# A change to a kernel

A Trainium2 kernel in raw Bass for eight cores. Each change is traced through the code before it is run; then its result is given, and at the end why.

## The inputs

From the reference program:

~~~python
D_MODEL = 1024
BATCH = 8
SEQ = 2048
DEPTH = 1
DEC_BATCH = 128
DEC_SEQ = 8
PAST_LEN = 16384
PAGE_SIZE = 128
D_MIX = D_MODEL
D_REC = D_MIX // 2
D_CONV = D_MIX - D_REC
H_REC = 4
DK = D_REC // H_REC
DV = D_REC // H_REC
CONV_W = 3
D_FF = 4 * D_MODEL
CHUNK = 64
N_MOD = 6
N_IN = 4 * D_REC + 3 * D_CONV
SPLITS = (D_REC, 2 * D_REC, 3 * D_REC, 4 * D_REC,
          4 * D_REC + D_CONV, 4 * D_REC + 2 * D_CONV)
EPS = 1e-6
kernel_name = "hymba_hgrn2_shortconv_adaln_step"
def setup_inputs(seed: int = 0) -> dict:
    key = jax.random.key(seed)
    ks = jax.random.split(key, 16)
    f32 = jnp.float32
    nrm = lambda k, shp, s: jax.random.normal(k, shp, f32) * s
    return {
        "x_prompt": nrm(ks[0], (BATCH, SEQ, D_MODEL), 1.0),
        "x_sample": nrm(ks[1], (DEC_BATCH, DEC_SEQ, D_MODEL), 1.0),
        "state_rec": nrm(ks[2], (DEPTH, DEC_BATCH, H_REC, DK, DV), 1.0),
        "state_conv": nrm(ks[3], (DEPTH, DEC_BATCH, CONV_W - 1, D_CONV), 1.0),
        "c_prompt": nrm(ks[4], (BATCH, D_MODEL), 1.0),
        "c_sample": nrm(ks[5], (DEC_BATCH, D_MODEL), 1.0),
        "lower_bounds": nrm(ks[6], (DEPTH + 1, D_REC), 0.1),
        "w_ada": nrm(ks[7], (DEPTH, D_MODEL, N_MOD * D_MODEL), 0.5 * D_MODEL ** -0.5),
        "b_ada": nrm(ks[8], (DEPTH, N_MOD * D_MODEL), 0.02),
        "w_in": nrm(ks[9], (DEPTH, D_MODEL, N_IN), D_MODEL ** -0.5),
        "w_conv": nrm(ks[10], (DEPTH, CONV_W, D_CONV), CONV_W ** -0.5),
        "g_onorm": 1.0 + nrm(ks[11], (DEPTH, D_REC), 0.02),
        "w_out": nrm(ks[12], (DEPTH, D_MIX, D_MODEL), D_MIX ** -0.5),
        "w_up": nrm(ks[13], (DEPTH, D_MODEL, D_FF), D_MODEL ** -0.5),
        "w_down": nrm(ks[14], (DEPTH, D_FF, D_MODEL), D_FF ** -0.5),
        "g_final": 1.0 + nrm(ks[15], (D_MODEL,), 0.02),
    }
~~~

## The kernel

This version passes the check below. Parts that the changes do not touch are left out, as marked.

~~~python
import heapq
import math
from contextlib import ExitStack
import numpy as np
import concourse.bass as bass
import concourse.mybir as mybir
from concourse.ap import AP
from concourse.bass_utils import run_bass_kernel_spmd
F32 = mybir.dt.float32
BF16 = mybir.dt.bfloat16
ALU = mybir.AluOpType
AF = mybir.ActivationFunctionType
# ... lines 13 to 16 left out
ENGS = ["pe", "act", "dve", "pool", "sp"]
class Buf:
    __slots__ = ("name", "w", "r", "rng", "group", "ov", "dram")
    def __init__(self, name, rng=None, group=None):
# ... lines 21 to 24 left out
        self.group = group
# ... lines 26 to 28 left out
                 "signal", "cnt", "snap", "wn", "vbs", "__dict__")
class Prog:
    DMA_BW = 330.0
    HW_SHARE = 0.15
    SWDGE_DEPTH = 6
    LAT = {"pe": 200.0, "act": 180.0, "dve": 180.0, "pool": 200.0, "sp": 60.0}
    PE_SLACK = 300.0
    DMA_SLACK = 4000.0
# ... lines 37 to 43 stand in the diff
        self.bufs = {}
        self.chans = {}
        self.base = 0
        self.swdge = []
        self.tenants = []
        self.vb_of = {}
    def bank(self, cls):
        k = len(self.tenants)
        name = "%s~%d" % (cls, k)
        self.bufs[name] = Buf(name)
        self.tenants.append((cls, name))
        self.vb_of[name] = k
        return k, name
    def buf(self, name, rng=None, group=None):
        assert name not in self.bufs, name
        x = self.bufs[name] = Buf(name, rng, group)
        return x
# ... lines 61 to 65 left out
    def overlaps(self, x):
        if x.ov is None:
            x.ov = []
            if x.rng is not None:
                for y in self.bufs.values():
                    if y is not x and y.rng is not None and y.rng[0] < x.rng[1] and x.rng[0] < y.rng[1]:
                        if x.group is None or x.group != y.group:
                            x.ov.append(y)
        return x.ov
    def op(self, eng, fn, r=(), w=(), cost=100.0, dma=None, prio=None):
        o = Op()
        o.eng, o.fn, o.cost, o.dma = eng, fn, cost, dma
# ... lines 78 to 116 left out
    def schedule(self):
        ops = self.ops
# ... lines 119 to 142 left out
        def room(o):
            for v in o.vbs:
                if home[v] is None:
# ... lines 146 to 148 left out
                    spare = len(idle) - sum(max(0, min(lo - count[k], len(turn[k]))) for k, (lo, hi) in self.CAPS.items() if k != c)
# ... lines 150 to 161 left out
        S = {"seq": 0, "tq": 0.0, "win": 0, "wbusy": 0.0, "cold": True}
# ... lines 163 to 175 left out
        def advance(to):
            while S["tq"] < to - 1e-9:
# ... lines 178 to 181 left out
                step = min(min(queue[k][0][1] / v for k, v in r.items()), to - S["tq"])
# ... lines 183 to 185 left out
                for k in r:
                    if queue[k][0][1] <= 1e-6:
                        o, _ = queue[k].pop(0)
# ... lines 189 to 257 left out
        while True:
# ... lines 259 to 264 left out
            t, _, kind, o = heapq.heappop(ev)
# ... lines 266 to 292 left out
    def emit(self, plan):
# ... lines 294 to 348 left out
        with ExitStack() as es:
# ... lines 350 to 376 left out
            def _(t):
                run("pe", t)
            @block.scalar
            def _(t):
                run("act", t)
            @block.vector
            def _(t):
                run("dve", t)
            @block.gpsimd
            def _(t):
                run("pool", t)
            @block.sync
            def _(t):
# ... lines 390 to 397 left out
def assemble(plan):
    nc = bass.Bass("TRN2", target_bir_lowering=False)
    def din(name, shape):
        return nc.dram_tensor(name, shape, F32, kind="ExternalInput").ap()
    def dout(name, shape):
        return nc.dram_tensor(name, shape, F32, kind="ExternalOutput").ap()
# ... lines 404 to 408 left out
    gfin_d = din("g_final", [1024]); cF_d = din("constF", [128, NCF]); cB_d = din("constB", [128, NCD])
    yp_d = dout("yp", [2048, 1024]); ys_d = dout("ys", [128, 1024]); recp_d = dout("recp", [128, 512])
    convp_d = dout("convp", [128, 4, 2]); recs_d = dout("recs", [16, 128, 512]); convs_d = dout("convs", [128, 4, 32])
    x1_d = nc.dram_tensor("x1", [17, 128, 1024], F32, kind="Internal").ap()
    gate_d = nc.dram_tensor("gates", [17, 2048], F32, kind="Internal").ap()
    kv_d = nc.dram_tensor("kvs", [2, 128, 512], BF16, kind="Internal").ap()
    P = Prog(nc)
    es = ExitStack()
    es.enter_context(nc.allow_non_contiguous_dma(reason="small one-time strided vector loads / state rows"))
    def mm(specs, r, w, prio=None):
        specs = list(specs)
        def fn(e):
            ins = None
            for (o_, l_, r_, st, sp_) in specs:
                ins = e.matmul(o_, lhsT=l_, rhs=r_, start=st, stop=sp_, skip_group_check=True)
            return ins
        c = sum(max(nfree(s[2]) * 0.4167 + 2.5, 25.0) for s in specs)
        return P.op("pe", fn, r, w, c, prio=prio)
    def tr(specs, r, w, prio=None):
        specs = list(specs)
        def fn(e):
            ins = None
            for (o_, i_, id_) in specs:
                ins = e.transpose(out=o_, in_=i_, identity=id_)
            return ins
        return P.op("pe", fn, r, w, 56.0 * len(specs), prio=prio)
    def act(out, in_, func, r, w, scale=None, bias=None, accum=None, prio=None):
        kw = {}
        c = 70.0 + nfree(in_) * 0.84
        if scale is not None:
            kw["scale"] = scale
            c += 0 if isinstance(scale, float) else 93
        if bias is not None:
            kw["bias"] = bias
            c += 0 if isinstance(bias, float) else 93
        if accum is not None:
            kw["accum_out"] = accum
            c += 93
        return P.op("act", lambda e: e.activation(out=out, in_=in_, func=func, **kw), r, w, c, prio=prio)
# ... lines 448 to 450 left out
    def tt(eng, out, in0, in1, op, r, w, prio=None, mode=1.0):
        return P.op(eng, lambda e: e.tensor_tensor(out=out, in0=in0, in1=in1, op=op), r, w, vec_cost(eng, out, mode), prio=prio)
    def ts(eng, out, in0, s1, s2, op0, op1, r, w, prio=None, mode=2.0):
        if op1 is None:
            f = lambda e: e.tensor_scalar(out=out, in0=in0, scalar1=s1, scalar2=None, op0=op0)
        else:
            f = lambda e: e.tensor_scalar(out=out, in0=in0, scalar1=s1, scalar2=s2, op0=op0, op1=op1)
        return P.op(eng, f, r, w, vec_cost(eng, out, mode), prio=prio)
    def stt(out, in0, scalar, in1, op0, op1, r, w, prio=None):
        return P.op("dve", lambda e: e.scalar_tensor_tensor(out=out, in0=in0, scalar=scalar, in1=in1, op0=op0, op1=op1),
                    r, w, vec_cost("dve", out, 1.0) + 45.0, prio=prio)
    def scan(out, d0, d1, r, w, prio=None):
        return P.op("dve", lambda e: e.tensor_tensor_scan(out=out, data0=d0, data1=d1, initial=0.0, op0=ALU.mult, op1=ALU.add),
                    r, w, vec_cost("dve", out, 0.5), prio=prio)
    def copy(eng, out, in_, r, w, prio=None):
        if eng == "act":
            return act(out, in_, AF.Copy, r, w, prio=prio)
        return P.op(eng, lambda e: e.tensor_copy(out=out, in_=in_), r, w, vec_cost(eng, out, 1.0), prio=prio)
    def memset(eng, ap, val, w):
        return P.op(eng, lambda e: e.memset(ap, val), [], w, 200.0)
    def dma(eng, out, in_, r, w, nbytes, prio=None, after=()):
        c = {"pool": 1000.0, "sp": 600.0, "act": 100.0}[eng]
# ... lines 473 to 479 stand in the diff
        n = 1
        for d in shape[1:]:
            n *= d
        size = n * (4 if dt == F32 else 2)
        size = (size + 31) // 32 * 32
        if offset is None:
            offset = at["p"]
            at["p"] += size
        t = nc.alloc_sbuf_tensor_at(name, shape, dt, offset=SB0 + offset)
        return t, (offset, offset + size)
    def one(name, shape, dt=F32, offset=None):
        t, rg = place(name, shape, dt, offset)
        P.buf(name, rg)
        return t
    SB0 = (nc.sbuf_base + 63) // 64 * 64
    SBN = nc.sbuf_usable_end - SB0
    class Ring:
        def __init__(self, name, n, shape, dt=F32, offset=None):
            self.t, self.names, self.i = [], [], 0
            for k in range(n):
                t, rg = place("%s%d" % (name, k), shape, dt, offset)
                if offset is not None:
                    offset = rg[1]
                P.buf("%s%d" % (name, k), rg)
                self.t.append(t)
                self.names.append("%s%d" % (name, k))
            self.end = rg[1]
        def take(self):
            k = self.i % len(self.t)
            self.i += 1
            return self.t[k], self.names[k]
    win, win_n = [], []
    for j in range(7):
        t, rg = place("win%d" % j, [128, 8, 512], BF16)
        P.buf("win%d" % j, rg); win.append(t); win_n.append("win%d" % j)
    wout, wout_n = [], []
# ... lines 516 to 525 stand in the diff
    qdR = Ring("qd", 4, [128, 512], BF16)
    nkR = Ring("nk", 4, [128, 512], BF16)
    k0 = at["p"]
    ktR = Ring("kt", 3, [128, 512], BF16)
    vtR = Ring("vt", 4, [128, 512], BF16)
    sgR = Ring("sg", 4, [128, 512])
    mix = []
    def mix_slot(i, offset=None):
        t, rg = place("mix%d" % i, [128, 8, 256], BF16, offset)
        for j in range(8):
            P.buf("mix%d_%d" % (i, j), (rg[0] + j * 512, rg[0] + (j + 1) * 512))
        mix.append(t)
    m0 = a0 + 32768
# ... lines 539 to 543 left out
    ubR = Ring("ub", 2, [128, 2, 260])
    bgr = one("bgr", [128, 512], BF16, offset=at["p"])
    ucar = one("ucar", [128, 4, 32]); uco = one("uco", [128, 4, 32])
    ucR = Ring("uc", 2, [128, 4, 2])
    decR = Ring("dec", 3, [128, 4, 4])
    shl = one("shl", [128, 8, 2], BF16); cfe = one("cfe", [128, 8]); ecf = one("ecf", [128, 4])
    lbv = one("lbv", [128, 4]); oml = one("oml", [128, 4]); lnoml = one("lnoml", [128, 4])
    vecT = one("vecT", [128, 72]); scT = one("scT", [128, 8, 17], BF16)
# ... lines 552 to 560 stand in the diff
    WX = Ring("WX", 4, [128, 512], F32, offset=u0 + 16384)
    nT = [one("nT%d" % i, [128, 8, 256], BF16, offset=u0 + 4096 * i) for i in range(2)]
    E2R = Ring("E2_", 2, [128, 512], F32, offset=u0 + 12288)
    qd2R = Ring("qx", 2, [128, 512], BF16, offset=8 * 8192 + 4096)
    nk2R = Ring("nx", 2, [128, 512], BF16, offset=8 * 8192 + 6144)
    St, St_n = [], []
# ... lines 567 to 574 stand in the diff
    WR = Ring("W", 9, [128, 512])
    class View(Ring):
        def __init__(self, items):
            self.t, self.names, self.i = [x[0] for x in items], [x[1] for x in items], 0
    wall = list(zip(WR.t, WR.names)) + list(zip(WX.t, WX.names))
    NBR = View(wall[0:2]); WT = View(wall[2:5]); WF = View(wall[5:9]); ER = View(wall[9:13])
# ... lines 581 to 596 stand in the diff
    mix_slot(2, at["p"])
    cin = one("cin", [128, 8, 17], F32, offset=at["p"]); ctmp = one("ctmp", [128, 8, 17], F32, offset=at["p"] + 544)
    gfin_b = one("gfin_b", [128, 1024])
    md0 = at["p"]
    modT = one("modT", [128, 32, 17])
    kmS = one("kmS", [128, 512], BF16, offset=md0)
    cF = one("cF", [128, NCF]); selb = one("selb", [128, 2], BF16); cb0 = at["p"]
    cB = one("cB", [128, NCB_], BF16)
    kS = one("kS", [128, 512], BF16, offset=cb0 + 2 * CS64); vS = one("vS", [128, 512], BF16, offset=cb0 + 2 * CS8)
# ... lines 606 to 608 left out
    ident = cB[:, CI:CI + 128]; onesb = cB[:, CO:CO + 128]
    badaT = vecT[:, 0:48]; lbT = vecT[:, 48:56].rearrange("p (r h) -> p r h", h=4)
    wcT = vecT[:, 56:68].rearrange("p (j c) -> p j c", c=4); gon = vecT[:, 68:72]
    PSB = {n_: nc.alloc_psum_tensor(n_, [128, 512], F32) for n_ in Prog.BANKS}
    class Banks:
        def __init__(self, cls):
            self.cls = cls
        def take(self):
            k, n = P.bank(self.cls)
            return PSB[plan[0][k] if plan else "B0"], n
    GA, MR, NR, UR, OR, DR, PR, GB, YB = (Banks(c) for c in "GMNUODPXY")
    MB2 = 1024 * 512 * 4
    ada_slot = {}
    flat = lambda t: t[:].rearrange("p k n -> p (k n)")
    def load_ada(j):
        t, n = (ada0R if j < 4 else adaR).take()
        ada_slot[j] = (t, n)
        dma("pool", flat(t), wada_d[j], [], [n], MB2)
    def load_in(j):
        dma("pool", flat(win[j]), win_d[j], [], [win_n[j]], MB2)
    def load_states():
        for q in range(2):
            dma("pool", flat(St[q]), srec_d[:, q * 4096:(q + 1) * 4096], [], [St_n[q]], MB2)
    def load_out(j):
# ... lines 633 to 640 stand in the diff
    dma("sp", cF[:], cF_d[:, :], [], ["cF"], 128 * 4 * NCF)
    dma("sp", vecT[:], vec_d[:, :], [], ["vecT"], 128 * 288)
    memset("pool", cB[:, CO:CO + 128], 1.0, ["cBm"])
    for c0, n in ((CS64, 64), (CS8, 8)):
        memset("pool", cB[:, c0:c0 + 512], 1.0, ["cBm"])
        memset("pool", cB[:, c0:c0 + 512].rearrange("p (c t) -> p c t", t=n)[:, :, 0:1], 0.0, ["cBm"])
    act(ctmp[:], cin[:], AF.Exp, ["cin"], ["ctmp"], scale=-1.0)
    act(ctmp[:], ctmp[:], AF.Ln, ["ctmp"], ["ctmp"], bias=1.0)
    act(ctmp[:], ctmp[:], AF.Exp, ["ctmp"], ["ctmp"], scale=-1.0)
    tt("dve", scT[:], cin[:], ctmp[:], ALU.mult, ["cin", "ctmp"], ["scT"])
    tt("dve", lbv[:], lbT[:, 1, :], lbT[:, 0, :], ALU.subtract, ["vecT"], ["lbv"])
    act(oml[:], lbv[:], AF.Exp, ["lbv"], ["oml"])
    act(oml[:], oml[:], AF.Ln, ["oml"], ["oml"], bias=1.0)
    tt("dve", lnoml[:], lbv[:], oml[:], ALU.subtract, ["lbv", "oml"], ["lnoml"])
    act(lbv[:], oml[:], AF.Exp, ["oml"], ["lbv"], scale=-1.0)
    ts("dve", oml[:], lbv[:], -1.0, 1.0, ALU.mult, ALU.add, ["lbv"], ["oml"])
    ts("dve", gon, gon, math.sqrt(128.0), None, ALU.mult, None, ["vecT"], ["vecT"])
    mod_bank = {}
    def mod_block(bi, first, j0, out_j0):
        if first:
            mod_bank[0] = DR.take()
        bank, bn = mod_bank[0]
        t, n = ada_slot[bi]
        c0 = 0 if first else 68
        for cj in range(4):
            col = c0 + cj * 17
            mm([(bank[:, col:col + 17], t[:, k, cj * 128:(cj + 1) * 128], scT[:, k, :], k == 0, k == 7) for k in range(8)],
               [n, "scT"], [bn])
        if not first:
            tt("dve", modT[:, out_j0:out_j0 + 8, :], bank[:, 0:136].rearrange("p (a b) -> p a b", b=17),
# ... lines 671 to 673 left out
    def gate_half(bi, g, half, gt, gt_n):
        t, n = ada_slot[bi]
        bank, bn = DR.take()
        mm([(bank[0:17, :], scT[:, k, :], t[:, k, :], k == 0, k == 7) for k in range(8)], [n, "scT"], [bn])
        c0 = half * 512
        tt("dve", gt[0:17, c0:c0 + 512], bank[0:17, :], gt[0:17, c0:c0 + 512], ALU.add, [bn, gt_n], [gt_n])
    def gates(g, after=()):
# ... lines 681 to 686 left out
    def gates_wide(sample):
# ... lines 688 to 693 left out
        for half in range(2):
# ... lines 695 to 701 left out
            mm(specs, [n, "scT", "selb", "bgr"] + ([exn] if sample else []), [bn])
            copy("act", G[:, half * 512:(half + 1) * 512], bank[:, :], [bn], [gn])
    def bias_rows():
        (b_, bn), (c_, cn) = WT.take(), WT.take()
        dma("sp", b_[0:4, :], bg4_d[:, :], [], [bn], 4 * 2048)
        copy("dve", selb[0:4, :], cF[0:4, 2:4], ["cF"], ["selb"])
        copy("dve", bgr[0:4, :], b_[0:4, :], [bn], ["bgr"])
        tt("dve", c_[0:4, :], b_[0:4, :], bgr[0:4, :], ALU.subtract, [bn, "bgr"], [cn])
        ts("dve", b_[0:4, :], bgr[0:4, :], cF[0:4, 0:1], None, ALU.mult, None, ["bgr", "cF", cn], [bn])
        stt(bgr[0:4, :], c_[0:4, :], cF[0:4, 1:2], b_[0:4, :], ALU.mult, ALU.add, [cn, bn, "cF"], ["bgr"])
    def load_gates(g, sample=True, prompt=True):
        gd = gate_d[:, g * 1024:(g + 1) * 1024]
        if prompt:
            dma("sp", Gp[:], gd[0:1, :].to_broadcast([128, 1024]), ["gated%d" % g], ["Gp"], 128 * 4096)
        if sample:
            dma("sp", Gs[:], AP(gate_d.tensor, 2048 + g * 1024, [[2048, 16], [0, 8], [1, 1024]]), ["gated%d" % g], ["Gs"], 128 * 4096)
    def rstd(src, src_n, junk, junk_n):
        s_, sn = stR.take()
        act(junk, src, AF.Square, [src_n], [junk_n, sn], accum=s_[:])
# ... lines 721 to 723 left out
    def fetch(src_d, rdeps, ring=None, eng="act"):
        x, xn = (ring or xnR).take()
        dma(eng, x[:], src_d, rdeps, [xn], 128 * 4096)
        return x, xn
    def normed(src_d, rdeps, buf=None):
        x, xn = buf or fetch(src_d, rdeps)
        nb, nbn = NBR.take()
        nbv = nb[:].bitcast(BF16)
# ... lines 732 to 743 stand in the diff
            scb = AP(modT, (j_sc + 4 * jh) * 17 + 1, [[544, 128], [17, 4], [1, 16], [0, 8]])
            shb = AP(modT, (j_sh + 4 * jh) * 17 + 1, [[544, 128], [17, 4], [1, 16], [0, 8]])
            tt("dve", tmv, trv, scb, ALU.mult, [Mn, "modT%d" % (j_sc // 8)], [Wn])
            tt("dve", hv, tmv, shb, ALU.add, [Wn, "modT%d" % (j_sh // 8)], [dst_n])
    def norm1(kind, ti, eng="act"):
        hi = (0, 2, 1)[hcnt[0]] if hcnt[0] < 3 else (hcnt[0] + 1) % 2
        h, hn = hT[hi], "hT%d" % hi
        hcnt[0] += 1
        if kind == "s":
            nbv, nbn = normed(xs_d[:, :], [])
            sample_mod(nbv, nbn, h, hn, 0, 0, 8)
            return h, hn
        nbs = [normed(None, None, fetch(xp_d[(ti * 2 + b) * 128:(ti * 2 + b + 1) * 128, :], [], None, eng)) for b in range(2)]
        for jh in range(2):
            M, Mn = NR.take()
            Mb = M[:, :].bitcast(BF16)
            for b in range(2):
                tr([(Mb[:, j * 256 + b * 128:j * 256 + (b + 1) * 128], nbs[b][0][:, (jh * 4 + j) * 128:(jh * 4 + j + 1) * 128], ident)
                    for j in range(4)], [nbs[b][1], "cB"], [Mn])
            for j in range(4):
                jj = jh * 4 + j
                ts("dve", h[:, jj, :], Mb[:, j * 256:(j + 1) * 256], modT[:, 8 + jj, 0:1], modT[:, jj, 0:1], ALU.mult, ALU.add,
                   [Mn, "modT0", "modT1"], [hn], mode=1.0)
# ... lines 767 to 769 left out
    def norm_first(ti):
# ... lines 771 to 773 left out
        for jh in range(2):
            M, Mn = NR.take()
            Mb = M[:, :].bitcast(BF16)
# ... lines 777 to 795 left out
        bank, bn = DR.take()
# ... lines 797 to 803 left out
    state = {"T": None, "dec": None, "uc": None, "mixi": 0}
    def proj(h, hn, blk, heads, TT):
        bank, bn = GA.take()
# ... lines 807 to 810 left out
    def mixer_tile(kind, ti, last, h, hn, xblk, mark=()):
# ... lines 812 to 858 left out
        for b in range(NB):
            bank, bn = GA.take()
            mm([(bank[:, :], h[:, k, b * 128:(b + 1) * 128], win[2][:, k, :], k == 0, k == 7) for k in range(8)], [win_n[2], hn], [bn])
            v_, vn = (vt2R if third else vtR).take()
            copy("dve" if first else "act", v_[:], bank[:, :], [bn], [vn])
            vt.append((v_, vn))
        yield "V"
        for g, heads in enumerate(groups):
            bank, bn = proj(h, hn, 0, heads, TT)
            q_, qn = (qd2R if third else qdR).take()
            tt("dve", q_[:], bank[:, :], Eg[g][0][:], ALU.mult, [bn, Eg[g][1]], [qn])
# ... lines 870 to 877 left out
        for g, heads in enumerate(groups):
            bank, bn = proj(h, hn, 3, heads, TT)
            A_, an = WF.take()
            act(A_[:], bank[:, :], AF.Exp, [bn], [an], scale=-1.0)
            act(A_[:], A_[:], AF.Ln, [an], [an], bias=1.0)
            act(A_[:], A_[:], AF.Exp, [an], [an], scale=-1.0)
            s_, sn = (sg2R if third else sgR).take()
            for i, hd in enumerate(heads):
                stt(s_[:, i * TT:(i + 1) * TT], bank[:, i * TT:(i + 1) * TT], gon[:, hd:hd + 1], A_[:, i * TT:(i + 1) * TT], ALU.mult, ALU.mult,
# ... lines 887 to 893 stand in the diff
        for b in range(NB):
            t0 = b * 128
            v_, vn = vt[b]
            M, Mn = MR.take()
            Mb = M[:, :].bitcast(BF16)
            tr([(Mb[:, hd * 128:(hd + 1) * 128], hv(nk, hd, t0, t0 + 128), ident) for hd in range(4)], dn(nk) + ["cB"], [Mn])
            k_, kn = ktR.take()
            copy("act", k_[:], Mb[:, 0:512], [Mn], [kn])
            M, Mn = MR.take()
            mm([(M[:, hd * 128:(hd + 1) * 128], hv(nk, hd, t0, t0 + 128), hv(qd, hd, t0, t0 + 128), True, True) for hd in range(4)],
               dn(nk) + dn(qd), [Mn])
            sm, smn = smR.take()
            tt("dve", sm[:].rearrange("p (h t) -> p h t", t=128), M[:, :].rearrange("p (h t) -> p h t", t=128),
               nmask.unsqueeze(1).to_broadcast([128, 4, 128]), ALU.mult, [Mn, "cBm"], [smn])
            O, On = OR.take()
            mm([(O[:, hd * 128:(hd + 1) * 128], v_[:, hd * 128:(hd + 1) * 128], sm[:, hd * 128:(hd + 1) * 128], hd == 0, False) for hd in range(4)],
               [vn, smn], [On])
            def inter(ci, sb, sbn):
                mm([(O[:, hd * 128 + ci * C:hd * 128 + (ci + 1) * C], sb[:, hd * 128:(hd + 1) * 128],
# ... lines 913 to 916 left out
            if kind == "p":
                for ci in range(NCB):
                    c = b * NCB + ci
                    U, Un = UR.take()
                    mm([(U[:, hd * 128:(hd + 1) * 128], k_[64 * ci:64 * ci + 64, hd * 128:(hd + 1) * 128],
# ... lines 922 to 942 left out
            M, Mn = MR.take()
            mm([(M[:, :], onesb, sq[:], True, True)], [sqn, "cB"], [Mn])
            R_, rn = WT.take()
            act(R_[:], M[:, :], AF.Ln, [Mn], [rn], bias=128.0 * EPS)
            act(R_[:], R_[:], AF.Exp, [rn], [rn], scale=-0.5)
            tt("dve", R_[:], O[:, :], R_[:], ALU.mult, [On, rn], [rn])
            for g, heads in enumerate(groups):
                h0 = heads[0]
                tt("dve" if last else "pool", mx[:, h0:h0 + NH, t0:t0 + 128], R_[:, h0 * 128:(h0 + NH) * 128].rearrange("p (h t) -> p h t", t=128),
                   sg[g][0][:].rearrange("p (h t) -> p h t", t=TT)[:, :, t0:t0 + 128], ALU.mult, [rn, sg[g][1]], [mxn[hd] for hd in heads])
        yield "R"
        if kind == "p":
            uc, ucn = ucR.take()
        css, ys = [], []
        for g, ccs in enumerate(groups):
            bC, nC = proj(h, hn, 5, ccs, TT)
            cs, csn = ER.take()
            copy("act", cs[:], bC[:, :], [nC], [csn])
            css.append((cs, csn))
        yield "C"
        for g, ccs in enumerate(groups):
            cs, csn = css[g]
            bH, nH = proj(h, hn, 6, ccs, TT)
            ub, ubn = ubR.take()
            y, yn = WF.take()
            ys.append((y, yn))
            if kind == "p":
                uv = ub[:, :, 0:258]
                if state["uc"] is None:
                    memset("pool", uv[:, :, 0:2], 0.0, [ubn])
                else:
# ... lines 974 to 983 stand in the diff
                    for j in (1, 2):
                        stt(yi, uv[:, i, j:j + 256], wcT[:, j, cc:cc + 1], yi, ALU.mult, ALU.add, [ubn, "vecT", yn], [yn])
            else:
                for i, cc in enumerate(ccs):
                    if i > 0 and i % 2 == 0:
                        ub, ubn = ubR.take()
                    uf = ub[:].rearrange("p a b -> p (a b)")
                    uv = uf[:, (i % 2) * 160:(i % 2) * 160 + 160].rearrange("p (s t) -> p s t", t=10)
                    w8 = lambda t: t.rearrange("p (s t) -> p s t", t=8)
                    copy("pool", uv[:, :, 0:2], ucar[:, cc, :].rearrange("p (s j) -> p s j", j=2), ["ucar"], [ubn])
                    tt("dve", uv[:, :, 2:10], w8(cs[:, i * 128:(i + 1) * 128]), w8(bH[:, i * 128:(i + 1) * 128]), ALU.mult, [csn, nH], [ubn])
                    copy("pool", uco[:, cc, :].rearrange("p (s j) -> p s j", j=2), uv[:, :, 8:10], [ubn], ["uco"])
                    yv = w8(y[:, i * 128:(i + 1) * 128])
                    act(yv, uv[:, :, 0:8], AF.Copy, [ubn, "vecT"], [yn], scale=wcT[:, 0, cc:cc + 1])
                    for j in (1, 2):
                        stt(yv, uv[:, :, j:j + 8], wcT[:, j, cc:cc + 1], yv, ALU.mult, ALU.add, [ubn, "vecT", yn], [yn])
        if kind == "p":
            state["uc"] = (uc, ucn)
        yield "H"
        for g, ccs in enumerate(groups):
            y, yn = ys[g]
            bB, nB = proj(h, hn, 4, ccs, TT)
            tt("dve", mx[:, 4 + ccs[0]:4 + ccs[0] + NH, 0:TT], bB[:, :].rearrange("p (c t) -> p c t", t=TT),
# ... lines 1007 to 1013 stand in the diff
            tt("pool", y[:].rearrange("p (h v) -> p h v", v=128), Tp[:].rearrange("p (h v) -> p h v", v=128),
               dp[:, :, cp:cp + 1].to_broadcast([128, 4, 128]), ALU.mult, [tpn, dpn], [yn])
            dma("sp", recp_d[:, :], y[:], [yn], ["recp"], 262144)
        G, gn = (Gp, "Gp") if kind == "p" else (Gs, "Gs")
        for b in range(NB):
            xr, xrn = xrR.take()
            src = xp_d[(ti * 2 + b) * 128:(ti * 2 + b + 1) * 128, :] if kind == "p" else xs_d[:, :]
            dma("sp", xr[:], src, [], [xrn], 128 * 4096, after=mark)
            for dh in range(2):
                bank, bn = PR.take()
                mm([(bank[:, :], mx[:, j, b * 128:(b + 1) * 128], wout[dh][:, j, :], j == 0, j == 7) for j in range(8)], mxn + [wout_n[dh], gn], [bn])
                W, Wn = WT.take()
                sl = slice(dh * 512, (dh + 1) * 512)
# ... lines 1027 to 1054 stand in the diff
        S, Sn = SR.take()
        dma("sp", S[:], srec_d[:, ci * 512:(ci + 1) * 512], [], [Sn], 262144)
        ts("dve", kmS[:], kS[:], cF[:, CR8 + ci:CR8 + ci + 1], None, ALU.mult, None, ["kS", "cF"], ["kmS", "modT0", "modT1"], mode=1.0)
        U, Un = YB.take()
        mm([(U[:, hd * 128:(hd + 1) * 128], kmS[:, hd * 128:(hd + 1) * 128], vS[:, hd * 128:(hd + 1) * 128], True, True)
            for hd in range(4)], ["kmS", "vS"], [Un])
        tt("dve", S[:], S[:], U[:, :], ALU.subtract, [Sn, Un], [Sn])
        tt("pool", v3(S), v3(S), decS.t[0][:, :, ci:ci + 1].to_broadcast([128, 4, 128]), ALU.mult, [Sn, "decs0"], [Sn])
        dma("sp", recs_d[ci], S[:], [Sn], ["recs%d" % ci], 262144)
    def down(blocks, first):
        banks = {}
        xr = {}
        for s, blk in enumerate(blocks):
            xr[s] = xrR.take()
# ... lines 1069 to 1075 stand in the diff
            G, gn = (Gs, "Gs") if blocks[s] == SAMPLE else (Gp, "Gp")
            W, Wn = WB.take()
            sl = slice(dh * 512, (dh + 1) * 512)
            x, xn = xr[s]
            tt("dve", W[:], bank[:, :], G[:, sl], ALU.mult, [bn, gn], [Wn])
            tt("pool", x[:, sl], x[:, sl], W[:], ALU.add, [xn, Wn], [xn])
        def final(s):
            x, xn = xr[s]
            W, Wn = WB.take()
            s_, sn = rstd(x[:], xn, W[:].bitcast(BF16), Wn)
            stt(x[:], x[:], s_[:], gfin_b[:], ALU.mult, ALU.mult, [xn, sn, "gfin_b"], [xn])
            blk = blocks[s]
            dst = ys_d[:, :] if blk == SAMPLE else yp_d[blk * 128:(blk + 1) * 128, :]
            dma("sp", dst, x[:], [xn], ["y%d" % blk], 128 * 4096)
        def finish(s):
            x, xn = xr[s]
            sums = []
            pieces = [(0, 512, "pool"), (512, 768, "dve"), (768, 1024, "dve")]
            for c0, c1, eng in pieces:
# ... lines 1095 to 1101 stand in the diff
                tt("dve", W[:, 0:c1 - c0], bank[:, 0:c1 - c0], Gp[:, c0:c1], ALU.mult, [bn, "Gp"], [Wn])
                tt(eng, x[:, c0:c1], x[:, c0:c1], W[:, 0:c1 - c0], ALU.add, [xn, Wn], [xn])
                s_, sn = stR.take()
                act(W[:].bitcast(BF16)[:, 0:c1 - c0], x[:, c0:c1], AF.Square, [xn], [Wn, sn], accum=s_[:])
                sums.append((s_, sn))
                if c1 < 1024:
                    tt("pool", x[:, c0:c1], x[:, c0:c1], gfin_b[:, c0:c1], ALU.mult, [xn, "gfin_b"], [xn])
            (a_, an), (b_, bn), (s_, sn) = sums
            tt("dve", a_[:], a_[:], b_[:], ALU.add, [an, bn], [an])
            ts("dve", a_[:], a_[:], 1.0 / 1024, EPS, ALU.mult, ALU.add, [an], [an])
            act(s_[:], s_[:], AF.Ln, [sn, an], [sn], scale=1.0 / 1024, bias=a_[:])
            act(s_[:], s_[:], AF.Exp, [sn], [sn], scale=-0.5)
            blk = blocks[s]
            rows = yp_d[blk * 128:(blk + 1) * 128, :]
            y, yn = xnR.take()
            stt(y[:, 768:1024], x[:, 768:1024], s_[:], gfin_b[:, 768:1024], ALU.mult, ALU.mult, [xn, sn, "gfin_b"], [yn])
            ts("dve", y[:, 512:768], x[:, 512:768], s_[:], None, ALU.mult, None, [xn, sn], [yn])
            z, zn = xnR.take()
            act(z[:, 0:512], x[:, 0:512], AF.Copy, [xn, sn], [zn], scale=s_[:])
            dma("act", rows[:, 0:512], z[:, 0:512], [zn], ["y%da" % blk], 128 * 2048)
            dma("sp", rows[:, 512:1024], y[:, 512:1024], [yn], ["y%db" % blk], 128 * 2048)
        if first:
            for dh in range(2):
                for s in range(len(blocks)):
                    banks[(s, dh)] = GB.take()
                for a in range(4):
                    for s in range(len(blocks)):
                        part(s, dh, a)
                for s in range(len(blocks)):
                    evac(s, dh)
            for s in range(len(blocks)):
                final(s)
        else:
            for s in range(len(blocks)):
                if blocks[s] == 15:
                    finish(s)
                    continue
                for dh in range(2):
                    banks[(s, dh)] = GB.take()
                    for a in range(4):
                        part(s, dh, a)
                    evac(s, dh)
                final(s)
    def keep():
        dma("sp", kS[:], kv_d[0], ["kvd0"], ["kS"], 131072)
        dma("sp", vS[:], kv_d[1], ["kvd1"], ["vS"], 131072)
        states.extend(range(16))
    SAMPLE = 16
    states = []
    tiles = [("p", 0), ("p", 1), ("p", 2), ("p", 3), ("s", 0), ("p", 4), ("p", 5), ("p", 6), ("p", 7)]
    hs = {}
    bgroups = [[SAMPLE, 0, 1], [2, 3, 4], [5, 6, 7], [8, 9, 10], [11, 12, 13], [14, 15]]
    late = []
    def gen(n_):
        kind, ti = tiles[n_]
        return mixer_tile(kind, ti, kind == "p" and ti == 7, hs[n_][0], hs[n_][1], SAMPLE if kind == "s" else ti * 2, late if n_ < 3 else ())
    load_first(0)
    load_ada(2); load_ada(3)
    load_in(1)
    load_first(1)
    load_ada(0); load_ada(1)
    load_in(2)
    for n_ in range(2):
        hs[n_] = norm_first(n_)
# ... lines 1166 to 1168 left out
    def steps(ns, names):
        for step in names:
            for n_ in ns:
                assert next(gs[n_]) == step
    for n_ in range(2):
        mod_first(n_, False)
# ... lines 1175 to 1178 left out
    for n_ in range(2):
        mod_first(n_, True)
    steps((0, 1), "FV")
    hs[2] = norm1(*tiles[2], eng="pool")
    for j in (0, 3, 5, 6, 4):
        load_in(j)
    gs.append(gen(2))
# ... lines 1186 to 1188 left out
    late.append([o for o in P.ops if o.eng == "pe"][-1])
# ... lines 1190 to 1196 left out
    hs[3] = norm1(*tiles[3])
    steps((2,), "CHB")
    gates_wide(True)
    dma("sp", ucar[:].rearrange("p c t -> p (c t)"), scv_d[:, :], [], ["ucar"], 128 * 512, after=late)
    for g_ in gs:
        for _ in g_:
# ... lines 1203 to 1207 left out
    for n_ in range(3, len(tiles)):
        if n_ + 1 < len(tiles):
            hs[n_ + 1] = norm1(*tiles[n_ + 1])
        for step in gen(n_):
            if n_ == 3 and step == "F":
                late_mod(0)
                load_ada(8); load_ada(9)
            if n_ == 3 and step == "G":
                late_mod(1)
                load_ada(10); load_ada(11)
# ... lines 1218 to 1243 stand in the diff
        es.close()
        return P.schedule()
    P.emit(plan)
    es.close()
    return nc
def _consts():
    cf = np.zeros((128, NCF), np.float32)
# ... lines 1251 to 1264 left out
def kernel(x_prompt, x_sample, state_rec, state_conv, c_prompt, c_sample, lower_bounds, w_ada, b_ada,
# ... lines 1266 to 1273 left out
    blk = lambda w: np.ascontiguousarray(f(w).reshape(8, 128, -1, 512).transpose(2, 1, 0, 3).reshape(-1, 128, 4096))
    wdn = f(w_down)[0].reshape(4, 8, 128, 2, 512).transpose(3, 0, 2, 1, 4).reshape(8, 128, 4096)
# ... lines 1276 to 1300 left out
~~~

## The check

Each version is built for the chip and then run in the instruction-level simulator with its race detector on. The run must end, and the outputs must be finite and agree with the reference within bounds. A version can fail by a data race, a semaphore race, a deadlock, NaN or inf, wrong values, a read of memory that it has not written, or a refusal by the build. The simulator fills memory that was never written with NaN and refuses most reads of bytes that still belong to an earlier tile. The race detector takes semaphore waits and drains, with what follows from them, as order. Queue order serves between TensorE's matmuls and transposes, except in the row-tile case below; on another engine it does not order a compute instruction's write after an earlier compute instruction's read, whatever the distance. It also counts as data races, when nothing orders them, two engines on one PSUM bank and 32-partition quadrant, reads included; two matmuls from different row tiles of one tiling mode into one bank and quadrant; and two Pool instructions in which different Q7 cores both read or both write the same 16 partitions, the cores being counted from each operand's start partition. A wait on an engine's compute instruction covers its earlier compute instructions. Most reads of SBUF or PSUM bytes last written under another tensor's name are refused, padding included.

## Change 1, to the kernel above

~~~diff
--- before.py
+++ after.py
@@ -37,7 +37,7 @@
     POOL_SLACK = 3000.0
     BANKS = ["B%d" % i for i in range(8)]
     CAPS = {"G": (2, 4), "M": (1, 2), "N": (0, 1), "U": (2, 3), "O": (1, 2), "D": (0, 1), "P": (0, 2), "X": (0, 8), "Y": (0, 1)}
-    FIFO = "PXU"
+    FIFO = "PXUN"
     def __init__(self, nc):
         self.nc = nc
         self.ops = []
@@ -473,7 +473,6 @@
         o = P.op(eng, lambda e: e.dma_start(out=out, in_=in_), r, w, c, dma=float(nbytes), prio=prio)
         o.preds += [(d, True) for d in after]
         return o
-    UPORD = (1, 2, 0, 3, 5, 6, 4, 7)
     at = {"p": 0}
     top = {"m": 0}
     def place(name, shape, dt=F32, offset=None):
@@ -516,10 +515,6 @@
     for j in range(2):
         t, rg = place("wout%d" % j, [128, 8, 512], BF16)
         P.buf("wout%d" % j, rg); wout.append(t); wout_n.append("wout%d" % j)
-    wup, wup_n = [], []
-    for j in range(8):
-        t, rg = place("wup%d" % j, [128, 8, 512], BF16, offset=j * 8192)
-        P.buf("wup%d" % j, rg); wup.append(t); wup_n.append("wup%d" % j)
     a0 = at["p"]
     hT = [one("hT%d" % i, [128, 8, 256], BF16) for i in range(2)]
     hT.append(one("hT2", [128, 8, 256], BF16, offset=8 * 8192))
@@ -552,9 +547,8 @@
     at["p"] = max(at["p"], a0 + 7 * 8192)
     ada0R = Ring("adaf", 4, [128, 8, 512], BF16, offset=k0)
     uT, _ = place("uT", [128, 32, 384], BF16, offset=a0)
-    for i, fc in enumerate([4 * b + i for b in UPORD for i in range(4)]):
-        P.buf("uT%d" % fc, (a0 + i * 768, a0 + (i + 1) * 768))
-    upos = {fc: i for i, fc in enumerate([4 * b + i for b in UPORD for i in range(4)])}
+    for fc in range(32):
+        P.buf("uT%d" % fc, (a0 + fc * 768, a0 + (fc + 1) * 768))
     u0 = at["p"]
     at["p"] += 24576
     adaR = Ring("ada", 2, [128, 8, 512], BF16, offset=u0)
@@ -567,8 +561,12 @@
     for q in range(2):
         t, rg = place("St%d" % q, [128, 8, 512], BF16, offset=u0 + q * 8192)
         P.buf("St%d" % q, rg); St.append(t); St_n.append("St%d" % q)
+    wup, wup_n = [], []
+    for j, off in enumerate((u0, u0 + 8192, 8192, 2 * 8192, 0, 3 * 8192, 5 * 8192, 6 * 8192)):
+        t, rg = place("wup%d" % j, [128, 8, 512], BF16, offset=off)
+        P.buf("wup%d" % j, rg); wup.append(t); wup_n.append("wup%d" % j)
     wdn, wdn_n = [], []
-    for j, off in enumerate((u0, u0 + 8192, u0 + 16384, a0 - 8192, a0 + 24576, a0 + 32768, a0 + 40960, a0 + 49152)):
+    for j, off in enumerate((4 * 8192, u0 + 16384, 7 * 8192, 8 * 8192, a0 + 24576, a0 + 32768, a0 + 40960, a0 + 49152)):
         t, rg = place("wdn%d" % j, [128, 8, 512], BF16, offset=off)
         P.buf("wdn%d" % j, rg); wdn.append(t); wdn_n.append("wdn%d" % j)
     w0 = at["p"]
@@ -581,16 +579,16 @@
     h2T, _ = place("h2T", [128, 8, 384], BF16, offset=w0 + 6 * 2048)
     for s in range(3):
         P.buf("h2T%d" % s, (w0 + 6 * 2048, w0 + 9 * 2048), group="h2T")
-    h2T0, _ = place("h2T0", [128, 8, 384], BF16, offset=m0)
-    for s in range(3):
-        P.buf("h2T0_%d" % s, (m0, m0 + 6144), group="h2T0")
     xnR = Ring("xn", 2, [128, 1024])
     xrR = Ring("xr", 3, [128, 1024])
     xG = at["p"]
     Gp = one("Gp", [128, 1024]); Gs = one("Gs", [128, 1024])
     SR = Ring("S", 2, [128, 512], F32, offset=xG + 4096)
+    h2T0, _ = place("h2T0", [128, 8, 384], BF16, offset=xG + 4096)
+    for s in range(3):
+        P.buf("h2T0_%d" % s, (xG + 4096, xG + 4096 + 6144), group="h2T0")
     xeR = Ring("xe", 2, [128, 1024], F32, offset=xG)
-    SbF = (one("rout", [128, 512], F32, offset=xG + 4096), "rout")
+    SbF = (one("rout", [128, 512], F32, offset=xG + 8192 + 2048), "rout")
     sg2R = Ring("sx", 2, [128, 512], F32, offset=xG + 4096)
     A2R = Ring("A2_", 2, [128, 512], F32, offset=at["p"])
     vt2R = Ring("vx", 2, [128, 512], BF16, offset=at["p"] + 2048)
@@ -633,8 +631,8 @@
         dma("pool", flat(wout[j]), wout_d[j], [], [wout_n[j]], MB2)
     def load_up(j):
         dma("pool", flat(wup[j]), wup_d[j], [], [wup_n[j]], MB2)
-    def load_dn(j):
-        dma("pool", flat(wdn[j]), wdn_d[j], [], [wdn_n[j]], MB2)
+    def load_dn(j, after=()):
+        dma("pool", flat(wdn[j]), wdn_d[j], [], [wdn_n[j]], MB2, after=after)
     P.buf("cBm", P.bufs["cB"].rng, "cB")
     dma("sp", cin[:].rearrange("p k n -> p (k n)"), cc_d[:, :], [], ["cin"], 128 * 544)
     dma("pool", cB[:, 0:NCD], cB_d[:, :], [], ["cB"], 128 * 4 * NCD)
@@ -732,12 +730,12 @@
         s_, sn = rstd(x[:], xn, nbv, nbn)
         ts("dve", nbv, x[:], s_[:], None, ALU.mult, None, [xn, sn], [nbn])
         return nbv, nbn
-    def sample_mod(nbv, nbn, dst, dst_n, c0, j_sh, j_sc):
+    def sample_mod(nbv, nbn, dst, dst_n, c0, j_sh, j_sc, spare=None):
         M, Mn = NR.take()
         Mb = M[:, :].bitcast(BF16)
         tr([(Mb[:, j * 128:(j + 1) * 128], nbv[:, j * 128:(j + 1) * 128], ident) for j in range(8)], [nbn, "cB"], [Mn])
         for jh in range(2):
-            W, Wn = WT.take()
+            W, Wn = (spare[0][:, jh * 512:(jh + 1) * 512], spare[1]) if spare else WT.take()
             trv = Mb[:, jh * 512:(jh + 1) * 512].rearrange("p (j s t) -> p j s t", s=16, t=8)
             tmv = W[:].rearrange("p (j s t) -> p j s t", s=16, t=8)
             hv = dst[:, jh * 4:(jh + 1) * 4, c0:c0 + 128].rearrange("p j (s t) -> p j s t", t=8)
@@ -887,7 +885,7 @@
                     [bn, "vecT", an], [sn])
             sg[g] = (s_, sn)
         yield "G"
-        mi = state["mixi"] % 3
+        mi = (0, 1, 2, 0, 1, 0, 2, 1, 0)[state["mixi"]]
         state["mixi"] += 1
         mx = mix[mi]
         mxn = ["mix%d_%d" % (mi, j) for j in range(8)]
@@ -974,10 +972,7 @@
                     copy("pool", uv[:, :, 0:2], state["uc"][0][:, ccs[0]:ccs[0] + 2, :], [state["uc"][1]], [ubn])
                 tt("dve", uv[:, :, 2:258], cs[:].rearrange("p (c t) -> p c t", t=256), bH[:, :].rearrange("p (c t) -> p c t", t=256), ALU.mult,
                    [csn, nH], [ubn])
-                if last:
-                    copy("pool", uco[:, ccs[0]:ccs[0] + 2, 0:2], uv[:, :, 256:258], [ubn], ["uco"])
-                else:
-                    copy("pool", uc[:, ccs[0]:ccs[0] + 2, :], uv[:, :, 256:258], [ubn], [ucn])
+                copy("pool", uc[:, ccs[0]:ccs[0] + 2, :], uv[:, :, 256:258], [ubn], [ucn])
                 for i, cc in enumerate(ccs):
                     yi = y[:, i * 256:(i + 1) * 256]
                     act(yi, uv[:, i, 0:256], AF.Copy, [ubn, "vecT"], [yn], scale=wcT[:, 0, cc:cc + 1])
@@ -1007,7 +1002,10 @@
                y[:].rearrange("p (c t) -> p c t", t=TT), ALU.mult, [nB, yn], [mxn[4 + cc] for cc in ccs])
         yield "B"
         if last or kind == "s":
-            dma("sp", convp_d[:, :, :] if kind == "p" else convs_d[:, :, :], uco[:, :, 0:2] if kind == "p" else uco[:], ["uco"], ["convo" + kind], 65536)
+            if kind == "p":
+                dma("sp", convp_d[:, :, :], uc[:, :, :], [ucn], ["convop"], 4096)
+            else:
+                dma("sp", convs_d[:, :, :], uco[:], ["uco"], ["convos"], 65536)
         if last:
             Tp, tpn, dp, dpn, cp = state["T"]
             y, yn = SbF
@@ -1027,28 +1025,36 @@
                 tt("dve", W[:], bank[:, :], G[:, sl], ALU.mult, [bn, gn], [Wn])
                 tt("dve" if last else "pool", xr[:, sl], xr[:, sl], W[:], ALU.add, [xrn, Wn], [xrn])
             dma("sp", x1_d[xblk + b], xr[:], [xrn], ["x1_%d" % (xblk + b)], 128 * 4096)
-    def norm2(blocks, h2T, pre):
-        for s, blk in enumerate(blocks):
-            nbv, nbn = normed(None, None, fetch(x1_d[blk], ["x1_%d" % blk], None, "sp"))
+    def fetch2(blk):
+        return fetch(x1_d[blk], ["x1_%d" % blk], None, "sp")
+    def norm2(blocks, h2T, pre, s0=0, got=()):
+        for i, blk in enumerate(blocks):
+            s = s0 + i
+            x = got[i] if i < len(got) else fetch2(blk)
+            nbv, nbn = normed(None, None, x)
             if blk == SAMPLE:
-                sample_mod(nbv, nbn, h2T, pre + "%d" % s, s * 128, 16, 24)
+                sample_mod(nbv, nbn, h2T, pre + "%d" % s, s * 128, 16, 24, x)
                 continue
             M, Mn = NR.take()
             Mb = M[:, :].bitcast(BF16)
-            tr([(Mb[:, j * 128:(j + 1) * 128], nbv[:, j * 128:(j + 1) * 128], ident) for j in range(8)], [nbn, "cB"], [Mn])
+            tr([(Mb[:, j * 128:(j + 1) * 128], nbv[:, j * 128:(j + 1) * 128], ident) for j in range(8)], [nbn, "cB"], [Mn, pre + "%d" % s])
             for j in range(8):
                 ts("dve", h2T[:, j, s * 128:(s + 1) * 128], Mb[:, j * 128:(j + 1) * 128], modT[:, 24 + j, 0:1], modT[:, 16 + j, 0:1],
                    ALU.mult, ALU.add, [Mn, "modT2", "modT3"], [pre + "%d" % s], mode=1.0)
-    def up(blocks, h2T, pre):
+    def up(blocks, h2T, pre, f0=0, f1=32):
         N = 128 * len(blocks)
-        for fc in [4 * b + i for b in UPORD for i in range(4)]:
+        for fc in range(f0, f1):
             bank, bn = GB.take()
             mm([(bank[:, 0:N], wup[fc // 4][:, k, (fc % 4) * 128:(fc % 4 + 1) * 128], h2T[:, k, 0:N], k == 0, k == 7) for k in range(8)],
                [wup_n[fc // 4]] + [pre + "%d" % s for s in range(len(blocks))], [bn])
+            if pre == "h2T0_":
+                act(bank[:, 0:N], bank[:, 0:N], AF.Relu, [bn], [bn])
+                act(uT[:, fc, 0:N], bank[:, 0:N], AF.Square, [bn], ["uT%d" % fc])
+                continue
             W, Wn = WB.take()
             act(W[:, 0:N], bank[:, 0:N], AF.Relu, [bn], [Wn])
-            tt("dve", uT[:, upos[fc], 0:N], W[:, 0:N], bank[:, 0:N], ALU.mult, [Wn, bn], ["uT%d" % fc])
-            if states and upos[fc] % 8 == 4:
+            tt("dve", uT[:, fc, 0:N], W[:, 0:N], bank[:, 0:N], ALU.mult, [Wn, bn], ["uT%d" % fc])
+            if states and fc % 8 == 4:
                 state_step(states.pop(0))
     def state_step(ci):
         v3 = lambda t: t[:].rearrange("p (h v) -> p h v", v=128)
@@ -1069,7 +1075,7 @@
             dma("sp", xr[s][0][:], x1_d[blk], ["x1_%d" % blk], [xr[s][1]], 128 * 4096)
         def part(s, dh, a):
             bank, bn = banks[(s, dh)]
-            mm([(bank[:, :], uT[:, upos[a * 8 + k], s * 128:(s + 1) * 128], wdn[dh * 4 + a][:, k, :], a == 0 and k == 0, a == 3 and k == 7)
+            mm([(bank[:, :], uT[:, a * 8 + k, s * 128:(s + 1) * 128], wdn[dh * 4 + a][:, k, :], a == 0 and k == 0, a == 3 and k == 7)
                 for k in range(8)], ["uT%d" % (a * 8 + k) for k in range(8)] + [wdn_n[dh * 4 + a]], [bn])
         def evac(s, dh):
             bank, bn = banks[(s, dh)]
@@ -1095,7 +1101,7 @@
                 bank, bn = GB.take()
                 dh, h0 = c0 // 512, c0 % 512
                 for a in range(4):
-                    mm([(bank[:, 0:c1 - c0], uT[:, upos[a * 8 + k], s * 128:(s + 1) * 128], wdn[dh * 4 + a][:, k, h0:h0 + c1 - c0],
+                    mm([(bank[:, 0:c1 - c0], uT[:, a * 8 + k, s * 128:(s + 1) * 128], wdn[dh * 4 + a][:, k, h0:h0 + c1 - c0],
                          a == 0 and k == 0, a == 3 and k == 7) for k in range(8)],
                        ["uT%d" % (a * 8 + k) for k in range(8)] + [wdn_n[dh * 4 + a]], [bn])
                 W, Wn = WB.take()
@@ -1218,26 +1224,36 @@
             if n_ == 3 and step == "B":
                 gates(1)
                 load_states()
+            if step == "H" and n_ in (5, 6):
+                norm2(bgroups[0][n_ - 4:n_ - 3], h2T0, "h2T0_", n_ - 4)
+            if step == "H" and n_ == 7:
+                norm2(bgroups[0][0:1], h2T0, "h2T0_", 0)
+            if step == "F" and n_ + 1 == len(tiles):
+                got = [fetch2(blk) for blk in bgroups[1][:2]]
             if step == "B" and n_ + 1 == len(tiles):
-                WB = View(wall[2:6])
-                for j in UPORD[:7]:
+                for j in range(2, 8):
                     load_up(j)
-                norm2(bgroups[0], h2T0, "h2T0_")
-        if n_ == 6:
-            load_dn(0); load_dn(1)
-    load_up(7)
-    load_gates(1)
-    dma("sp", gfin_b[:], gfin_d.partition_broadcast(128), [], ["gfin_b"], 128 * 4096)
-    for j in (2, 3, 4, 6, 7):
-        load_dn(j)
-    WT = WB
+                load_dn(0)
+                load_dn(1)
+        if n_ == 5:
+            load_up(0); load_up(1)
+    mixed = [[o for o in P.ops if o.eng == "pe"][-1]]
+    for j in range(2, 8):
+        load_dn(j, mixed)
+    WB = WT = View(wall[2:6])
+    load_gates(1, sample=False)
     for n_, bl in enumerate(bgroups):
-        if n_ == 1:
-            keep()
-        up(bl, *((h2T, "h2T") if n_ else (h2T0, "h2T0_")))
         if n_ == 0:
-            load_dn(5)
-        if n_ + 1 < len(bgroups):
+            up(bl, h2T0, "h2T0_", 0, 12)
+            norm2(bgroups[1], h2T, "h2T", 0, got)
+            up(bl, h2T0, "h2T0_", 12, 32)
+            load_gates(1, prompt=False)
+            dma("sp", gfin_b[:], gfin_d.partition_broadcast(128), [], ["gfin_b"], 128 * 4096)
+        else:
+            if n_ == 1:
+                keep()
+            up(bl, h2T, "h2T")
+        if 0 < n_ < len(bgroups) - 1:
             norm2(bgroups[n_ + 1], h2T, "h2T")
         down(bl, n_ == 0)
     if plan is None:
~~~

### Trace

1. Hunks, in order.
- `FIFO` gains "N": slot order for the NR PSUM class.
- `UPORD` goes.
- `wup` leaves offsets j*8192.
- uT is indexed by plain fc.
- wup0..7 now sit at u0, u0+8192, 8192, 16384, 0, 24576, 40960, 49152.
- wdn0..3 move to 32768, u0+16384, 57344, 65536.
- h2T0 moves from m0 to xG+4096; `rout` moves to xG+10240.
- `load_dn` takes `after`.
- `sample_mod` takes a spare scratch.
- The mix slot now comes from the tuple (0,1,2,0,1,0,2,1,0).
- The last conv carry goes through uc.
- `norm2` is split by block, with s0 and got.
- `up` takes a range and a Relu/Square path in PSUM for h2T0.
- `down` and `finish` drop upos.
- The driver spreads norm2 over tiles 5 to 7 at step H, moves the weight loads and splits up.

2. FIFO with N. Does one more ordered class create a cycle? Tenants are taken in program order by `P.bank`. Each NR tenant is written by `tr` and read by a few `ts`, none of which reads a later NR tenant. The body of `room` is left out, so only this much is visible: FIFO order agrees with program order. No cycle follows from the printed lines.

3. uT. The old map was position by UPORD; the new one is fc itself, with `P.buf("uT%d" % fc, (a0 + fc * 768, ...))`. Writes in `up` use `uT[:, fc, 0:N]`, and reads in `part` use `uT[:, a * 8 + k, ...]`. fc=0, 17 and 31 map to bytes 0, 13056 and 23808 on both sides. The last one ends at 24576, where wdn4 (a0+24576) begins. Consistent.

4. wup slots. wup0 and wup1 overlay St0 and St1 (u0..u0+16384) and load after tile 5. St is loaded at tile 3 step B for the sample, tile 4. By program order the sample's use comes before the load. wup2..7 take win1, win2, win0, win3, win5 and win6, loaded at step B of tile 8. The last projection, `proj(h, hn, 4, ...)`, is issued before `yield "B"`, as are blocks 5 and 6. wdn0 over win4 also follows that point. wdn1 at u0+16384 covers WX, which serves ER and part of WF; their last reader is the `tt` into mx before "B". The result copy uses `SbF`, outside WX. wdn2 and wdn3 cover wout0 and wout1, and load after the tile loop, past the last output projection, with `mixed` as an explicit predecessor.

5. The spare in `sample_mod`. `W` becomes a slice of x, 512 fp32 columns, and `W[:]` still rearranges to (4,16,8). x was consumed by `normed` (`ts` to nbv reads it), and the later `tt` writes name spare[1]. The dependency is kept.

6. PSUM in `up`. `act(bank, bank, Relu)` followed by `act(uT, bank, Square)` gives relu squared. ScalarE may write a 4-byte dtype to PSUM, by the Trainium skill's PSUM page, and the bank is F32. Both are registered on bn, so the second is ordered after the first. Legal.

7. Conv carry. For the last tile both groups write `uc[:, ccs[0]:ccs[0]+2, :]`, i.e. columns 0:2 and 2:4. The DMA then reads all of uc, [128,4,2], into convp_d, [128,4,2], naming ucn. Every byte has been written.

8. h2T0's address. xG is taken before Gp and Gs. Gp is [xG, xG+4096) and Gs is [xG+4096, xG+8192), so at["p"] = xG+8192 afterwards. SR, xeR, SbF, sg2R, A2R and vt2R all carry explicit offsets and do not advance it. Next stands `mix_slot(2, at["p"])`, with rng [xG+8192, xG+12288). Its pieces mix2_0..3 are 512 bytes each, from xG+8192 to xG+10240. h2T0 is [xG+4096, xG+10240). So the top 2048 bytes of h2T0 are exactly mix2_0..3. Moving `rout` to xG+10240 clears it of h2T0, but mix2 still lies there. Are the two ever live together?

9. Lifetimes of mix2. state["mixi"] is advanced once per tile, after "G". Tiles 0, 1 and 2 take 0, 1, 2. Tile 3 takes 0, the sample (index 4) takes 1, tile 5 takes 0, tile 6 takes 2, tile 7 takes 1 and tile 8 takes 0. Tile 6 therefore owns mix2 from step R (`mx[:, h0:h0 + NH, t0:t0 + 128]`) to its output projection after "B".

10. Lifetimes of h2T0. `if step == "H" and n_ in (5, 6)` calls norm2 with s0 = 1 at tile 5 and s0 = 2 at tile 6. In row k of h2T0, block s occupies xG+4096 + k*768 + s*256 for 256 bytes.
- s=1, k=5: 3840+256 = 4096, so xG+8192..8448. That is mix2 j=0, tokens 0..127.
- s=2, k=5: xG+8448..8704. That is mix2 j=0, tokens 128..255.
- s=1, k=6: xG+8960..9216, in mix2_1.
- s=2, k=7: 5376+512 = 5888, xG+9984..10240, in mix2_3.

11. Running tile 6. At R, the `tt` on pool writes mix2 rows 0..3 for both 128-token halves, which erases h2T0_1's rows 5..7 made during tile 5. At H, the generator yields and the driver calls norm2 for block 1 with s0=2. Its `ts` writes `h2T[:, 5, 256:384]` over mix2 row 0, tokens 128..255. The generator then resumes, and after B the projection `mx[:, j, b * 128:(b + 1) * 128]` with b=1, j=0 reads xG+8448..8704, bytes last written as h2T0.

12. Could the dependency tracking save it? `overlaps` only adds ordering between mix2_j and h2T0_s, since neither shares the other's group. Program order here is write mix2, write h2T0, read mix2. In program order the clobber happens. Nothing copies mix2 away. The same holds for h2T0_1: written in tile 5, overwritten in tile 6, then read by `up(bl, h2T0, "h2T0_", 0, 12)` over k=5..7 with no rewrite in between. Tile 7's norm2 writes only s=0, whose rows 6 and 7 begin at xG+8704 and xG+9472, columns of s=0 alone.

13. Other tenants of h2T0's lower part. Gs is last read by the sample tile's output, index 4, before tile 5's H. The second load of Gs (`load_gates(1, prompt=False)`) and gfin_b come after both parts of `up` for group 0. SR is used only with states, from group 1. Those close.

14. `got`: two xn slots are fetched at F of tile 8. No printed use of xnR falls between that point and `norm2(bgroups[1], ..., got)`, as norm1 has no tile 9 and tile 8 has no norm2 call. The third block is fetched after slot 0 is consumed. Closed.

15. Weighing. The only fault found is the overlap of mix2 with h2T0 while both are live, and it is unavoidable in program order. It is met first in tile 6's output projection, where a matmul reads, under the mix2 tensor's name, bytes last written under h2T0's name. The check refuses such a read, so the wrong values that would follow are not reached. A race report is less likely. The forecast is a refused read of another tile's bytes.

Verdict before the run: it reads memory that it has not written, or goes out of bounds (chance of passing: 4 in 100).

### Result

The version read memory that it had not written, or went out of bounds.

~~~text
RuntimeError: Attempt to read data for sbuf tensor mix2_168 (id: 131) accessed memory that's potentially conflicting with
  - h2T0_158 (line 487, 
~~~

## Trying a fix

Steps 8 to 11 found this fault. The message's `mix2_168` is `mix2` and `h2T0_158` is `h2T0`, the two tensors that share xG+8192 to xG+10240; the message is cut after "line 487". A repair must end every use of `mix2` before tile 5 fills `h2T0`.

~~~diff
--- before.py
+++ after.py
@@ -886,5 +886,5 @@
             sg[g] = (s_, sn)
         yield "G"
-        mi = (0, 1, 2, 0, 1, 0, 2, 1, 0)[state["mixi"]]
+        mi = (0, 1, 2, 0, 1, 0, 1, 0, 1)[state["mixi"]]
         state["mixi"] += 1
         mx = mix[mi]
~~~

`mix2` now serves only index 2, finished before tile 5, so `h2T0` keeps its rows from tile 5 to the end of `up` for group 0, in both directions of the clobber. No space is added. Tiles 6 to 8 alternate two slots, each read by the output projection before its reuse. Ranges order that reuse. What remains is a fault hidden so far, likeliest in the PSUM order of the N class or a moved weight load. Chance of passing: 80 in 100.

The patched version passed the check.

The run confirms the cause: with `mix2` serving only index 2, the refusal is gone and the outputs agree. The patch cures the fault, since live ranges no longer meet. The "must" of the try is too strict: moving `h2T0` or `mix2` to bytes that are free at that time would end the overlap too. "Ranges order that reuse" is inexact as well: a reused slot carries the same names `mix0_j` or `mix1_j`, and `overlaps` skips the buffer itself, so that order has to come from the name entries, by way of `op`, whose body is left out. It gives up the third slot for tiles 6 to 8, so mixer slots are reused sooner there. The forecast's PSUM and weight-load worries did not show, but no hunk of the change was proven alone, and the patched version was not run on a chip.

## Why change 1 failed

Two buffers may share bytes, even in turns, as long as each write through one comes after the last read of what the other holds there. `overlaps` adds ordering and saves no data. Before the change, `h2T0` lay at `m0` and was filled only at "B" of the last tile, whose slot was `mix2` (8 % 3), at `at["p"]`.

A chip would be harmed: by the code's addresses and order, the write destroys live mixer output. That is not run.

The trace in hindsight. The trace's forecast was right, and by the real cause. Steps 8 to 11 decided it, and their byte sums recount correctly.

Step 4 is false in "WX, which serves ER and part of WF": `wall[9:13]` is exactly WX, while WF is `wall[5:9]`, all WR. So the last reader of WX is not the `tt` into `mx`, which reads a WF tile, but the `tt` that forms `uv` from `cs` before "H"; the conclusion for wdn1 still holds. Step 2 is false in "read by a few `ts`": in `sample_mod` the tenant is read by `tt`. Step 1 is false in saying that `wdn3` moves: seven `win` and two `wout` tiles of 8192 bytes put `a0` at 73728, so the old `a0 - 8192` is 65536, the same address as the new `8 * 8192`. Step 13 lists `gfin_b` under the lower part of `h2T0`, but it starts at xG+8192 and meets only the top 2048 bytes; its load does come after both parts of `up`.

Step 11 picks b=1, j=0; an operand read earlier in issue order, b=0, j=2 at xG+9216..9472, is clobbered too and went unnoticed. Step 12's second loss, h2T0_1 erased by tile 6's mix2, is also gone from the patched version: no tile from index 5 on writes mix2.

Steps 2, 4 and 12 lean partly on left-out bodies (`room`, the use of St, `op`). The failing run did not test the steps after tile 6; the patched version's pass covers them only as a whole.

To carry over. When a change moves a buffer over another's bytes, or changes when either of two such buffers is written or read, compute each piece's byte range from the layout and compare it with the write-to-last-read span of every tenant there; overlap tracking adds ordering but does not save live data.
